# A change to a kernel

A Trainium2 kernel in Tile for eight cores. Each change is traced through the code before it is run; then its result is given, and at the end why.

## The inputs

From the reference program:

~~~python
D_MODEL = 2048
BATCH = 1
SEQ = 256
DEPTH = 1
GRID_W = 64
N_MEM = 256
HEAD_DIM = 128
NA_HEADS = 8
NA_WIN_ROWS = 8
NA_WIN_COLS = 16
SG_GROUPS = 4
SG_CHUNK = 128
MEM_HEADS = 4
D_NA = NA_HEADS * HEAD_DIM
D_SG = SG_GROUPS * HEAD_DIM
D_MEM = MEM_HEADS * HEAD_DIM
D_MIX = D_NA + D_SG + D_MEM
D_IN = 3 * D_NA + 2 * D_SG + D_MEM
D_FF = 5632
EPS = 1e-6
NEG_INF = -1e30
kernel_name = "hybrid_natten_gmlp_memxattn_macaron"
_drawn_inputs = setup_float32
def setup_float32(seed: int = 0) -> dict:
    key = jax.random.key(0)
    ks = jax.random.split(key, 32)
    L = DEPTH
    def nrm(k, shape, scale):
        return jax.random.normal(k, shape, jnp.float32) * scale
    def gain(k, shape):
        return 1.0 + 0.05 * jax.random.normal(k, shape, jnp.float32)
    return {
        "x": nrm(ks[0], (BATCH, SEQ, D_MODEL), 1.0),
        "mem": nrm(ks[1], (BATCH, N_MEM, D_MODEL), 1.0),
        "ffn1_norm_pre": gain(ks[2], (L, D_MODEL)),
        "ffn1_w_gate_up": nrm(ks[3], (L, D_MODEL, 2 * D_FF), D_MODEL ** -0.5),
        "ffn1_w_down": nrm(ks[4], (L, D_FF, D_MODEL), D_FF ** -0.5),
        "ffn1_norm_post": gain(ks[5], (L, D_MODEL)),
        "mix_norm_pre": gain(ks[6], (L, D_MODEL)),
        "mem_norm": gain(ks[7], (L, D_MODEL)),
        "w_in": nrm(ks[8], (L, D_MODEL, D_IN), D_MODEL ** -0.5),
        "w_mem_kv": nrm(ks[9], (L, D_MODEL, 2 * D_MEM), D_MODEL ** -0.5),
        "na_rpb": nrm(ks[10], (L, NA_HEADS, 2 * NA_WIN_ROWS - 1, 2 * NA_WIN_COLS - 1), 0.1),
        "sg_ln_gain": gain(ks[11], (L, SG_GROUPS, HEAD_DIM)),
        "sg_ln_bias": nrm(ks[12], (L, SG_GROUPS, HEAD_DIM), 0.02),
        "sg_w_spatial": nrm(ks[13], (L, SG_GROUPS, SG_CHUNK, SG_CHUNK), SG_CHUNK ** -0.5),
        "sg_b_spatial": nrm(ks[14], (L, SG_GROUPS, SG_CHUNK), 0.02),
        "out_norm_na": gain(ks[15], (L, D_NA)),
        "out_norm_sg": gain(ks[16], (L, D_SG)),
        "out_norm_mem": gain(ks[17], (L, D_MEM)),
        "w_out": nrm(ks[18], (L, D_MIX, D_MODEL), D_MIX ** -0.5),
        "mix_norm_post": gain(ks[19], (L, D_MODEL)),
        "ffn2_norm_pre": gain(ks[20], (L, D_MODEL)),
        "ffn2_w_gate_up": nrm(ks[21], (L, D_MODEL, 2 * D_FF), D_MODEL ** -0.5),
        "ffn2_w_down": nrm(ks[22], (L, D_FF, D_MODEL), D_FF ** -0.5),
        "ffn2_norm_post": gain(ks[23], (L, D_MODEL)),
        "final_norm": gain(ks[24], (L, D_MODEL)),
    }
def setup_float32(seed=0):
    import zlib
    import numpy as np
    out = dict(_drawn_inputs(seed))
    spreads = {}
    factors = {'sg_ln_gain': 3.228,
     'sg_ln_bias': 8.0,
     'sg_b_spatial': 8.0,
     'out_norm_sg': 3.215,
     'out_norm_mem': 3.365,
     'ffn2_norm_post': 3.634}
    for name, (base, spread) in spreads.items():
        noise = np.random.default_rng([zlib.crc32(name.encode()), seed]).standard_normal(out[name].shape)
        drawn = base * np.exp(spread * noise) if base else spread * noise
        out[name] = __import__('jax').numpy.asarray(drawn.astype(out[name].dtype))
    for name, factor in factors.items():
        out[name] = (out[name] * factor).astype(out[name].dtype)
    return out
def setup_inputs():
    return {k: jnp.asarray(v).astype(jnp.bfloat16) for k, v in setup_float32(0).items()}
~~~

## The kernel

This version passes the check below. Parts that the changes do not touch are left out, as marked.

~~~python
from concourse import bass, mybir
BF = mybir.dt.bfloat16
F32 = mybir.dt.float32
A = mybir.AluOpType
AF = mybir.ActivationFunctionType
AX = mybir.AxisListType
ALL = [list(range(8))]
D = 2048
KT = 16
EPS = 1e-6
NEG = -1e30
SCALE = 128 ** -0.5
def input_shard_spec():
    return {}
class K:
    def __init__(self, tc, ins, out):
        self.tc, self.nc, self.ins, self.out = tc, tc.nc, ins, out
# ... lines 18 to 44 left out
    def load(self, us, out, in_):
        self.loads.append((us, out, in_))
    def pull(self, us, after=None):
        while self.loads and us > 0:
            t, o, i = self.loads.pop(0)
            us -= t
            d = self.nc.sync.dma_start(out=o, in_=i)
            if after is not None:
                self.tc.add_manual_dep(d.ins, after.ins.name, mybir.DependencyInfo(
                    mybir.DependencyClass.Sync, mybir.DependencyReason.DATA), reason="load behind exchange")
                after = None
    def pull_all(self, tile):
        n = max([i + 1 for i, (_, o, _) in enumerate(self.loads) if o.tensor is tile[:].tensor], default=0)
        self.pull(sum(l[0] for l in self.loads[:n]) - 0.01 if n else 0)
    def load_x(self):
        nc, cp, q = self.nc, self.cp, self.nc.sync
        self.rows = cp.tile([16, 128], BF, name="rows")
        self.xin = [self.xp.tile([128, D], BF, name="xin") for _ in range(2)]
        q.dma_start(out=self.xin[0][:, 0:1024], in_=self.ins["x"][0, 0:128, 0:1024])
        q.dma_start(out=self.xin[0][:, 1024:2048], in_=self.ins["x"][0, 0:128, 1024:2048])
        q.dma_start(out=self.rows[0:16, :], in_=self.ins["ffn1_norm_pre"][0].rearrange("(k f) -> k f", f=128))
        self.load_x1()
    def load_x1(self):
        self.nc.sync.dma_start(out=self.xin[1][:], in_=self.ins["x"][0, 128:256, :])
    def load_small1(self):
        nc, cp, ins, pid, grp = self.nc, self.cp, self.ins, self.pid, self.grp
        q = nc.sync
        self.rows2 = cp.tile([64, 128], BF, name="rows2")
        nc.gpsimd.memset(self.rows2[:], 0.0)
        q.dma_start(out=self.rows2[0:16, :], in_=ins["mem_norm"][0].rearrange("(k f) -> k f", f=128))
        q.dma_start(out=self.rows2[32:33, :], in_=ins["out_norm_na"][0:1, bass.ds(pid * 128, 128)])
        q.dma_start(out=self.rows2[33:34, :], in_=ins["out_norm_sg"][0:1, bass.ds(grp * 128, 128)])
        q.dma_start(out=self.rows2[34:35, :], in_=ins["out_norm_mem"][0:1, bass.ds(grp * 128, 128)])
        self.xres = []
        for hf in range(2):
            t = cp.tile([128, 256], BF, name=f"xres{hf}")
            q.dma_start(out=t[:], in_=ins["x"][0, bass.ds(pid * 16 + hf * 128, 16), :].rearrange("t (c f) -> t c f", f=256))
            self.xres.append(t)
        self.g = {}
        self.load_gain("ffn1_norm_post")
        self.load_gain("mix_norm_pre")
# ... lines 86 to 103 stand in the diff
            t = cp.tile([128, 4, 64], BF, name=f"bmr{hf}")
# ... lines 105 to 111 stand in the diff
    def col_gains(self, rows, name):
        nc = self.nc
        n = rows.shape[0]
        ps = self.ptp.tile([128, n], BF, name="tp")
        nc.tensor.transpose(ps[:], rows[:], self.ident[0:n, 0:n])
        t = self.cp.tile([128, n], F32, name=name)
        nc.vector.tensor_copy(t[:], ps[:])
        return t
    def prep_late(self):
        nc, cp = self.nc, self.cp
        ps = self.ptp.tile([128, 128], BF, name="tp")
        nc.tensor.transpose(ps[:], self.wsr[:], self.ident[:])
        self.wsT = cp.tile([128, 128], BF, name="wsT")
        nc.scalar.copy(self.wsT[:], ps[:])
        self.bm = []
        for hf in range(2):
            psb = self.ptp.tile([128, 256], F32, name="tp")
            nc.tensor.matmul(psb[:], self.flip[:], self.bmr[hf][:].rearrange("p a b -> p (a b)"), start=True, stop=True)
            t = cp.tile([128, 4, 64], F32, name=f"bm{hf}")
            nc.scalar.copy(t[:].rearrange("p a b -> p (a b)"), psb[:])
            for rr in range(2):
                v = t[rr * 64:(rr + 1) * 64]
                nc.gpsimd.affine_select(out=v[:, :, 16:64], in_=v[:, :, 16:64], compare_op=A.is_gt, fill=NEG,
                                        base=8 - 16, pattern=[[0, 4], [-1, 48]], channel_multiplier=1)
                nc.gpsimd.affine_select(out=v[:, :, 0:48], in_=v[:, :, 0:48], compare_op=A.is_ge, fill=NEG,
                                        base=8, pattern=[[0, 4], [1, 48]], channel_multiplier=-1)
            self.bm.append(t)
    def rsqrt(self, dst, src, n=1):
        self.nc.gpsimd.tensor_tensor(out=dst, in0=src, in1=self.mhalf[:, 0:n], op=A.pow)
    def transpose_x(self, hf, xT, gcol):
        nc = self.nc
        x = self.xin[hf]
        for k4 in range(4):
            ps = self.pacc.tile([128, 4, 128], BF, name="acc")
# ... lines 146 to 169 left out
        ps = self.ptp.tile([128, 128], F32, name="tp")
# ... lines 171 to 186 left out
    def gu(self, wgu, xk, rbc, hT, hf):
        nc = self.nc
        bank = [self.pacc.tile([128, 4, 128], F32, name="acc") for _ in range(3)]
# ... lines 190 to 192 left out
        def mm(k, n):
# ... lines 194 to 208 left out
        t = self.sm.tile([128, 6, 128], F32, name="gt")
        t2 = self.sm.tile([128, 5, 128], F32, name="gt2")
        s = self.sm.tile([128, 6, 128], F32, name="gs")
        def scale(o, i, n):
# ... lines 213 to 222 left out
    def down(self, wd, hT, hf, sems):
        nc, cc = self.nc, self.cc
        wv = wd[:].rearrange("p j (c i f) -> p j i c f", c=8, i=2)
        recv = self.recv[hf]
        for i in range(2):
            part = self.bp.tile([128, 8, 128], BF, name="part", bufs=3)
            for q in range(2):
                ps = self.pacc.tile([128, 512], F32, name="acc")
                for j in range(6):
                    lo = 0 if j < 5 else 64
# ... lines 233 to 242 left out
                if q == 1:
                    inc = cc.remote_dma_broadcast_einops(recv[:, :, i, :], part[:], remote_sem=sems[i],
                                                         rearrange="R (S p) c f -> S (p c) R f")
                    cc.wait_inc(sems[i], inc, acquire=[recv[:, :, i, :]])
# ... lines 247 to 249 left out
        ps = self.ptp.tile([128, 1], F32, name="tp")
        for n, c in enumerate(cols):
            nc.tensor.matmul(ps[:], self.bd[:].rearrange("p a b -> p (a b)"), c, start=(n == 0), stop=(n == len(cols) - 1))
        t = self.sm.tile([128, 2], F32, name="rr", bufs=4)
# ... lines 254 to 260 left out
    def chain(self, src, gpost, gnext, hres, hresg, w, sems, dst, rdst, keep, final):
        nc, cc = self.nc, self.cc
        ss = self.sm.tile([128, 4], F32, name="css", bufs=2)
        fg = self.sm.tile([128, 256], F32, name="fg", bufs=2)
        kind, f = src
        for i in range(2):
            sl = slice(i * 128, i * 128 + 128)
            if kind == "sum":
                ps = self.pacc.tile([128, 128], F32, name="acc")
# ... lines 270 to 272 left out
            else:
                fi = f[:, sl]
            junk = self.sm.tile([128, 256], BF, name="junkc", bufs=2)
            nc.scalar.activation(junk[:, sl], fi, AF.Square, accum_out=ss[:, i:i + 1])
            nc.vector.tensor_tensor(out=fg[:, sl], in0=fi, in1=gpost[:, sl], op=A.mult)
        yield
        fgp = self.sm.tile([128, 256], F32, name="fgp", bufs=2)
        nc.vector.tensor_tensor(out=fgp[:], in0=fg[:], in1=gnext[:], op=A.mult)
        r = self.row_r([ss[:, 0:1], ss[:, 1:2]], w)
        h = self.cp.tile([128, 256], F32, name=keep, bufs=2)
        if final:
            hg = self.sm.tile([128, 256], F32, name="s", bufs=2)
        else:
            hg = self.sm.tile([128, 256], BF, name="hg", bufs=2)
        if not final:
            nc.vector.scalar_tensor_tensor(out=hg[:], in0=fgp[:], scalar=r, in1=hresg[:], op0=A.mult, op1=A.add)
        nc.vector.scalar_tensor_tensor(out=h[:], in0=fg[:], scalar=r, in1=hres[:], op0=A.mult, op1=A.add)
        if final:
            nc.vector.scalar_tensor_tensor(out=hg[:], in0=fgp[:], scalar=r, in1=hresg[:], op0=A.mult, op1=A.add)
        junk = self.sm.tile([128, 256], BF, name="junkc", bufs=2)
        yield
        if final:
            nc.scalar.activation(junk[:], h[:], AF.Square, accum_out=ss[:, 2:3])
            r2 = self.row_r([ss[:, 2:3]], 1.0)
            o = self.bp.tile([128, 256], BF, name="fin", bufs=2)
            nc.vector.tensor_scalar(out=o[:], in0=hg[:], scalar1=r2, scalar2=None, op0=A.mult)
            inc = cc.remote_dma_broadcast_einops(dst[:], o[:], remote_sem=sems[0], repeat="R p f -> S p R f")
            cc.wait_inc(sems[0], inc, acquire=[dst[:]])
            yield
            return
        snd = self.bp.tile([128, 16, 8, 2], BF, name="snd", bufs=2)
        for i in range(2):
            ps = self.ptp.tile([128, 16, 8], BF, name="tp")
            nc.tensor.transpose(ps[:].rearrange("p t c -> p (t c)"), hg[:, i * 128:(i + 1) * 128], self.ident[:])
# ... lines 307 to 313 stand in the diff
        nc.scalar.activation(junk[:], h[:], AF.Square, accum_out=ss[:, 2:3])
        yield
        r2 = self.row_r([ss[:, 2:3]], 1.0)
        m16 = self.sm.tile([128, 16], F32, name="m16", bufs=2)
        nc.vector.tensor_scalar(out=m16[:], in0=self.bd16[:], scalar1=r2, scalar2=None, op0=A.mult)
        yield
# ... lines 320 to 326 stand in the diff
        yield
    def load_mixer(self, parts):
        nc, pid, grp = self.nc, self.pid, self.grp
        w = self.ins["w_in"][0].rearrange("(k p) f -> p k f", p=128)
        if 0 in parts:
            self.win = self.wp.tile([128, 6, 16, 128], BF, name="win")
        offs = (pid * 128, pid * 128 + 1024, pid * 128 + 2048, grp * 128 + 3072, grp * 128 + 3584, grp * 128 + 4096)
        for s in parts:
            for k in range(0, 16, 4):
                self.load(0.73, self.win[:, s, k:k + 4], w[:, k:k + 4, bass.ds(offs[s], 128)])
    def load_mem(self):
        nc, grp = self.nc, self.grp
        wk = self.ins["w_mem_kv"][0].rearrange("(k p) f -> p k f", p=128)
        self.memx = []
        for hf in range(2):
            t = self.xp.tile([128, D], BF, name="xin")
            self.load(1.57, t[:], self.ins["mem"][0, hf * 128:(hf + 1) * 128, :])
            self.memx.append(t)
    def load_wkv(self):
        nc, grp = self.nc, self.grp
        wk = self.ins["w_mem_kv"][0].rearrange("(k p) f -> p k f", p=128)
        self.wkv = self.wp.tile([128, 2, 16, 128], BF, name="wkv")
        for s, off in enumerate((grp * 128, grp * 128 + 512)):
            for k in range(0, 16, 4):
                self.load(0.73, self.wkv[:, s, k:k + 4], wk[:, k:k + 4, bass.ds(off, 128)])
    def load_wout(self):
        nc, pid = self.nc, self.pid
        w = self.ins["w_out"][0].rearrange("(k p) f -> p k f", p=128)
        self.wout = self.wp.tile([128, 16, 256], BF, name="wout")
        for k in range(0, 16, 8):
            self.load(1.57, self.wout[:, k:k + 8], w[:, k:k + 8, bass.ds(pid * 256, 256)])
    def mem_norm(self):
        for hf in range(2):
            r = self.tok_r(self.memx[hf])
            self.nc.vector.tensor_scalar(out=self.memx[hf][:], in0=self.memx[hf][:], scalar1=r, scalar2=None, op0=A.mult)
    def mem_T(self):
        nc = self.nc
        self.memT = self.bp.tile([128, 16, 256], BF, name="xT")
        for hf in range(2):
            x = self.memx[hf]
            for k4 in range(4):
                ps = self.ptp.tile([128, 4, 128], BF, name="tp")
                for kk in range(4):
# ... lines 370 to 376 stand in the diff
        memT = self.memT
        self.kmT = self.cp.tile([128, 256], BF, name="kmT")
        self.vm = self.cp.tile([128, 2, 128], BF, name="vm")
        ps = self.pacc.tile([128, 256], F32, name="acc")
        for k in range(16):
            nc.tensor.matmul(ps[:], self.wkv[:, 0, k, :], memT[:, k, :], start=(k == 0), stop=(k == 15))
            if k % 4 == 3:
                yield
        nc.scalar.copy(self.kmT[:], ps[:])
        ps = self.pacc.tile([128, 2, 128], F32, name="acc")
        for m in range(2):
            for k in range(16):
                nc.tensor.matmul(ps[:, m, :], memT[:, k, m * 128:(m + 1) * 128], self.wkv[:, 1, k, :],
                                 start=(k == 0), stop=(k == 15))
                if k % 8 == 7:
                    yield
        nc.scalar.copy(self.vm[:], ps[:])
    def proj_na(self, hf):
        nc = self.nc
        xk = self.xn1[:, hf].rearrange("p r (t k) -> p k (r t)", k=16)
        rb = self.rn1[:, hf].rearrange("p r t -> p (r t)")
        ps = self.pacc.tile([128, 2, 128], F32, name="acc")
        for s in range(2):
            for k in range(16):
                nc.tensor.matmul(ps[:, s, :], self.win[:, s, k, :], xk[:, k, :], start=(k == 0), stop=(k == 15))
                if k % 8 == 7:
                    yield
        nc.vector.tensor_tensor(out=self.qkv[:, 0:2, hf, :], in0=ps[:], in1=rb.unsqueeze(1).broadcast_to([128, 2, 128]), op=A.mult)
        ps = self.pacc.tile([128, 128], F32, name="acc")
        for k in range(16):
            nc.tensor.matmul(ps[:], xk[:, k, :], self.win[:, 2, k, :], start=(k == 0), stop=(k == 15))
            if k == 7:
                yield
        nc.scalar.copy(self.qkv[:, 2, hf, :], ps[:])
# ... lines 411 to 417 stand in the diff
        self.rcol = self.sm.tile([128, 1], F32, name="rcol")
        j = self.sm.tile([128, 128], F32, name="dg")
        nc.vector.tensor_tensor_reduce(out=j[:], in0=self.rsel[:], in1=self.ident[:], scale=1.0, scalar=0.0,
                                       op0=A.mult, op1=A.add, accum_out=self.rcol[:])
    def proj_unit(self):
        nc = self.nc
        xk = self.xsel.rearrange("p (r t k) -> p k (r t)", k=16, r=8)
        ps = self.pacc.tile([128, 128], F32, name="acc")
        for k in range(16):
            nc.tensor.matmul(ps[:], self.win[:, 5, k, :], xk[:, k, :], start=(k == 0), stop=(k == 15))
            if k == 7:
                yield
        self.qm = self.sm.tile([128, 128], BF, name="qm")
        nc.vector.tensor_tensor(out=self.qm[:], in0=ps[:], in1=self.rsel[:], op=A.mult)
        yield
        self.gs = self.sm.tile([128, 6, 128], F32, name="gs")
        self.uv = self.gs[:, 4:6].rearrange("p a b -> p (a b)")
        ps = self.pacc.tile([128, 128], F32, name="acc")
        for k in range(16):
            nc.tensor.matmul(ps[:], xk[:, k, :], self.win[:, 4, k, :], start=(k == 0), stop=(k == 15))
            if k == 7:
                yield
        nc.scalar.activation(self.uv[:, 128:256], ps[:], AF.Copy, scale=self.rcol[:])
        yield
        ps = self.pacc.tile([128, 128], F32, name="acc")
        for k in range(16):
            nc.tensor.matmul(ps[:], self.win[:, 3, k, :], xk[:, k, :], start=(k == 0), stop=(k == 15))
            if k == 7:
                yield
        nc.vector.tensor_tensor(out=self.uv[:, 0:128], in0=ps[:], in1=self.rsel[:], op=A.mult)
        yield
    def attn(self, slot):
        nc = self.nc
        ps = self.pacc.tile([128, 256], F32, name="acc")
        s = self.sm.tile([128, 256], F32, name="s", bufs=2)
        if slot < 2:
            nc.tensor.matmul(ps[:], self.qkv[:, 0, slot, :], self.qkv[:, 1].rearrange("p a b -> p (a b)"), start=True, stop=True)
            nc.vector.scalar_tensor_tensor(out=s[:], in0=ps[:], scalar=SCALE, in1=self.bm[slot][:].rearrange("p a b -> p (a b)"),
                                           op0=A.mult, op1=A.add)
            v, gcol, src = self.qkv[:, 2], 32, s
        else:
            nc.tensor.matmul(ps[:], self.qm[:], self.kmT[:], start=True, stop=True)
            v, gcol, src = self.vm[:], 34, ps
        st = self.sm.tile([128, 4], F32, name="st", bufs=2)
        nc.vector.tensor_reduce(out=st[:, 0:1], in_=src[:], axis=AX.X, op=A.max, negate=True)
        sc = 1.0
        if slot == 3:
            nc.vector.tensor_scalar(out=st[:, 0:1], in0=st[:, 0:1], scalar1=SCALE, scalar2=None, op0=A.mult)
            sc = SCALE
        p = self.sm.tile([128, 256], BF, name="p", bufs=2)
        nc.scalar.activation(p[:], src[:], AF.Exp, bias=st[:, 0:1], scale=sc, accum_out=st[:, 1:2])
        nc.vector.reciprocal(st[:, 2:3], st[:, 1:2])
        pn = self.sm.tile([128, 256], BF, name="pn", bufs=2)
        if slot < 2:
            nc.vector.scalar_tensor_tensor(out=pn[:], in0=p[:], scalar=st[:, 2:3], in1=self.rn1[:].rearrange("p h r t -> p (h r t)"),
                                           op0=A.mult, op1=A.mult)
        else:
            nc.vector.tensor_scalar(out=pn[:], in0=p[:], scalar1=st[:, 2:3], scalar2=None, op0=A.mult)
        yield
        pst = self.ptp.tile([128, 2, 128], BF, name="tp")
        for m in range(2):
            nc.tensor.transpose(pst[:, m, :], pn[:, m * 128:(m + 1) * 128], self.ident[:])
        pT = self.sm.tile([128, 2, 128], BF, name="pT", bufs=2)
        nc.vector.tensor_copy(pT[:], pst[:])
        yield
        ps = self.pacc.tile([128, 128], F32, name="acc")
        for m in range(2):
            nc.tensor.matmul(ps[:], v[:, m, :], pT[:, m, :], start=(m == 0), stop=(m == 1))
        yield from self.emit_y(ps[:], gcol, slot)
    def emit_y(self, yT, gcol, slot):
        nc, cc = self.nc, self.cc
        self.evy = nc.vector.tensor_scalar(out=self.ysend[:, slot, :], in0=yT, scalar1=self.gcol2[:, gcol:gcol + 1], scalar2=None, op0=A.mult)
        sem = self.sem_y[slot]
        inc = cc.remote_dma_broadcast_einops(self.yall[:, :, slot, :], self.ysend[:, slot, :], remote_sem=sem,
                                             repeat="R p f -> S p R f")
        cc.wait_inc(sem, inc, acquire=[self.yall[:, :, slot, :]])
        sq = self.sm.tile([128, 128], BF, name="sq", bufs=2)
        nc.scalar.activation(sq[:], yT, AF.Square)
# ... lines 496 to 571 stand in the diff
    def run(self):
        nc, tc, ins, cc = self.nc, self.tc, self.ins, self.cc
        pid = nc.partition_id()
        self.pid = pid
        self.grp = pid // 2
        self.half = pid % 2
        with tc.manual_schedule():
            self.body()
    def body(self):
        nc, tc, ins, cc = self.nc, self.tc, self.ins, self.cc
        s = iter(cc.sems)
# ... lines 583 to 589 stand in the diff
        self.load_x()
        self.consts()
        wgu1 = self.load_gu(ins["ffn1_w_gate_up"], True)
        wd1 = self.load_wd(ins["ffn1_w_down"])
        self.pull(99)
        gcol = self.col_gains(self.rows, "gcol")
        xT = self.bp.tile([128, 16, 256], BF, name="xT")
        self.transpose_x(0, xT, gcol)
        self.transpose_x(1, xT, gcol)
        rx = self.cp.tile([128, 2, 128], F32, name="rx")
        hT = self.bp.tile([128, 6, 256], BF, name="hT")
        ga = self.gu(wgu1, lambda k: xT[:, k, 0:128], rx[:, 0], hT, 0)
        gb = self.gu(wgu1, lambda k: xT[:, k, 128:256], rx[:, 1], hT, 1)
        rr = [self.tok_r(self.xin[hf]) for hf in range(2)]
        for k in range(12):
            take(ga, 1)
            take(gb, 1)
# ... lines 607 to 614 stand in the diff
        self.load_wout()
        take(ga)
        take(gb)
        wgu2 = self.load_gu(ins["ffn2_w_gate_up"], False)
        nc.scalar.preload_act_table_set("exp_and_others")
        hres = self.xres
        hresg = [self.pre_res(hres[hf], self.g["mix_norm_pre"]) for hf in range(2)]
        def ch1(hf):
            return self.chain(("sum", self.recv[hf]), self.g["ffn1_norm_post"], self.g["mix_norm_pre"], hres[hf], hresg[hf], 0.5,
                              sem_c[hf], self.xn1[:, hf], self.rn1[:, hf], "h1", False)
        da, db, ca, cb = self.down(wd1, hT, 0, sem_d[0]), self.down(wd1, hT, 1, sem_d[1]), ch1(0), ch1(1)
# ... lines 626 to 635 stand in the diff
        self.pull(1.4, self.ev)
# ... lines 637 to 729 stand in the diff
            return self.chain(("sum", self.recv[hf]), self.g["ffn2_norm_post"], self.g["final_norm"], h2[hf], hresg[hf], 0.5,
# ... lines 731 to 743 stand in the diff
def take(gen, n=10 ** 9):
    for _ in range(n):
        if next(gen, gen) is gen:
            return
def kernel(tc, ins, outs):
    k = K(tc, ins, outs[0])
    with tc.sbuf_pool(name="cp", bufs=1) as k.cp, tc.sbuf_pool(name="wp", bufs=1) as k.wp, \
            tc.sbuf_pool(name="xp", bufs=2) as k.xp, tc.sbuf_pool(name="bp", bufs=1) as k.bp, \
            tc.sbuf_pool(name="sm", bufs=1) as k.sm, tc.sbuf_pool(name="rp", bufs=1) as rp, \
            tc.psum_pool(name="pacc", bufs=6) as k.pacc, tc.psum_pool(name="ptp", bufs=2) as k.ptp:
        k.recv = [rp.tile([128, 8, 2, 128], BF, name=f"recv{i}") for i in range(2)]
        k.xn1 = rp.tile([128, 2, 8, 256], BF, name="xn1")
        k.xn2 = [k.xn1[:, 0], k.xn1[:, 1]]
# ... lines 757 to 766 stand in the diff
~~~

## The check

Each version is built for the chip and then run in the instruction-level simulator with its race detector on. The run must end, and the outputs must be finite and agree with the reference within bounds. A version can fail by a data race, a semaphore race, a deadlock, NaN or inf, wrong values, a read of memory that it has not written, or a refusal by the build. The simulator fills memory that was never written with NaN and refuses most reads of bytes that still belong to an earlier tile. Tile gives a tile its slot at its first write; tiles of one tag take their slots in the order in which the code first writes them, while other ready work may be reordered; a deadlock over slots is found when the kernel is built. The race detector takes semaphore waits and drains, with what follows from them, as order. Queue order serves between TensorE's matmuls and transposes, except in the row-tile case below; on another engine it does not order a compute instruction's write after an earlier compute instruction's read, whatever the distance. It also counts as data races, when nothing orders them, two engines on one PSUM bank and 32-partition quadrant, reads included; two matmuls from different row tiles of one tiling mode into one bank and quadrant; and two Pool instructions in which different Q7 cores both read or both write the same 16 partitions, the cores being counted from each operand's start partition. A wait on an engine's compute instruction covers its earlier compute instructions. Most reads of SBUF or PSUM bytes last written under another tensor's name are refused, padding included.

## Change 1, to the kernel above

~~~diff
--- before.py
+++ after.py
@@ -86,18 +86,17 @@
     def load_gain(self, n):
         t = self.cp.tile([128, 256], BF, name="g_" + n)
         a = self.ins[n][0, 0:1]
-        self.nc.sync.dma_start(out=t[:], in_=bass.AP(a.tensor, 0, [[0, 16], [256, 8], [1, 256]]))
+        self.load(0.2, t[:], bass.AP(a.tensor, 0, [[0, 16], [256, 8], [1, 256]]))
         self.g[n] = t
     def load_small2(self):
         nc, cp, ins, pid, grp = self.nc, self.cp, self.ins, self.pid, self.grp
-        q = nc.sync
         self.lng = cp.tile([128, 128], BF, name="lng")
         self.lnb = cp.tile([128, 128], BF, name="lnb")
         self.bsb = cp.tile([128, 128], BF, name="bsb")
         self.wsr = cp.tile([128, 128], BF, name="wsr")
         for t, n in ((self.lng, "sg_ln_gain"), (self.lnb, "sg_ln_bias"), (self.bsb, "sg_b_spatial")):
-            q.dma_start(out=t[:], in_=ins[n][0, bass.ds(grp, 1), :].broadcast_to([128, 128]))
-        q.dma_start(out=self.wsr[:], in_=ins["sg_w_spatial"][0, bass.ds(grp, 1), :, :].rearrange("o p q -> (o p) q"))
+            self.load(0.18, t[:], ins[n][0, bass.ds(grp, 1), :].broadcast_to([128, 128]))
+        self.load(0.18, self.wsr[:], ins["sg_w_spatial"][0, bass.ds(grp, 1), :, :].rearrange("o p q -> (o p) q"))
         self.bmr = []
         a = ins["na_rpb"][0, bass.ds(pid, 1), 0:1, 0:1]
         for hf in range(2):
@@ -105,7 +104,7 @@
             for rr in range(2):
                 r = hf * 2 + rr
                 src = bass.AP(a.tensor, a.offset + ((7 - r) * 31 - 48), [[1, 64], [31, 4], [1, 64]])
-                q.dma_start(out=t[rr * 64:(rr + 1) * 64], in_=src)
+                self.load(0.18, t[rr * 64:(rr + 1) * 64], src)
             self.bmr.append(t)
         for n in ("mix_norm_post", "ffn2_norm_pre", "ffn2_norm_post", "final_norm"):
             self.load_gain(n)
@@ -307,7 +306,7 @@
             if i == 0:
                 nc.scalar.copy(snd[:, :, :, i], ps[:])
             else:
-                self.ev = nc.vector.tensor_copy(snd[:, :, :, i], ps[:])
+                nc.vector.tensor_copy(snd[:, :, :, i], ps[:])
         inc = cc.remote_dma_broadcast_einops(dst[:], snd[:].rearrange("p t c i -> p (t c i)"), remote_sem=sems[0],
                                              repeat="R p f -> S p R f")
         cc.wait_inc(sems[0], inc, acquire=[dst[:]])
@@ -320,7 +319,7 @@
         ps = self.ptp.tile([128, 16], F32, name="tp")
         nc.tensor.matmul(ps[:], self.ones128[:], m16[:], start=True, stop=True)
         r16 = self.bp.tile([128, 16], F32, name="r16", bufs=2)
-        nc.vector.tensor_copy(r16[:], ps[:])
+        self.ev = nc.vector.tensor_copy(r16[:], ps[:])
         inc = cc.remote_dma_broadcast_einops(rdst, r16[:], remote_sem=sems[1], repeat="R p f -> S p R f")
         cc.wait_inc(sems[1], inc, acquire=[rdst])
         self.hout = h
@@ -370,7 +369,12 @@
                     k = k4 * 4 + kk
                     nc.tensor.transpose(ps[:, kk, :], x[:, k * 128:(k + 1) * 128], self.ident[:])
                 o = self.memT[:, k4 * 4:k4 * 4 + 4, hf * 128:(hf + 1) * 128]
-                nc.vector.tensor_tensor(out=o, in0=ps[:], in1=self.gcol2[:, k4 * 4:k4 * 4 + 4].unsqueeze(2).broadcast_to([128, 4, 128]), op=A.mult)
+                if k4 % 2 == 0:
+                    nc.vector.tensor_tensor(out=o, in0=ps[:], in1=self.gcol2[:, k4 * 4:k4 * 4 + 4].unsqueeze(2).broadcast_to([128, 4, 128]), op=A.mult)
+                else:
+                    for kk in range(4):
+                        k = k4 * 4 + kk
+                        nc.scalar.activation(o[:, kk, :], ps[:, kk, :], AF.Copy, scale=self.gcol2[:, k:k + 1])
                 yield
     def mem_kv(self):
         nc = self.nc
@@ -411,7 +415,7 @@
         yield
     def select_unit(self):
         nc = self.nc
-        self.xsel = self.bp.tile([128, 16, 256], BF, name="xT")[:, 0:8].rearrange("p a b -> p (a b)")
+        self.xsel = self.xp.tile([128, D], BF, name="xin")[:]
         nc.vector.tensor_copy(self.xsel[:], self.xn1[:, bass.ds(self.half, 1)].rearrange("p o r f -> p (o r f)"))
         self.rsel = self.sm.tile([128, 128], F32, name="rsel")
         nc.vector.tensor_copy(self.rsel[:], self.rn1[:, bass.ds(self.half, 1)].rearrange("p o r t -> p (o r t)"))
@@ -496,76 +500,85 @@
         yield
         ps = self.ptp.tile([128, 1], F32, name="tp")
         nc.tensor.matmul(ps[:], sq[:], self.ones[:], start=True, stop=True)
-        nc.vector.tensor_copy(self.sst[:, slot:slot + 1], ps[:])
-        yield
-    def spatial(self):
-        nc = self.nc
-        x = self.uv
+        c = (0, 1, 3, 2)[slot]
+        nc.vector.tensor_copy(self.sst[:, c:c + 1], ps[:])
+        yield
+    def gelu2(self, o, x, n):
+        nc = self.nc
         c0 = (2 / 3.141592653589793) ** 0.5
-        tt = self.sm.tile([128, 6, 128], F32, name="gt")
-        a, b, c = [tt[:, 2 * n:2 * n + 2].rearrange("p a b -> p (a b)") for n in range(3)]
+        a, b, c, th = [self.gt[:, n, :] for n in range(4)]
         nc.scalar.activation(a, x, AF.Square)
         nc.vector.tensor_scalar(out=b, in0=a, scalar1=c0 * 0.044715, scalar2=c0, op0=A.mult, op1=A.add)
         nc.vector.tensor_tensor(out=c, in0=b, in1=x, op=A.mult)
-        th, y2 = [self.gs[:, 2 * n:2 * n + 2].rearrange("p a b -> p (a b)") for n in range(2)]
         nc.scalar.activation(th, c, AF.Tanh)
-        nc.vector.scalar_tensor_tensor(out=y2, in0=th, scalar=1.0, in1=x, op0=A.add, op1=A.mult)
+        nc.vector.scalar_tensor_tensor(out=o, in0=th, scalar=1.0, in1=x, op0=A.add, op1=A.mult)
+    def spatial_v(self):
+        nc = self.nc
+        self.gt = self.sm.tile([128, 6, 128], F32, name="gt")
+        y2 = self.gs[:, 2, :]
+        self.gelu2(y2, self.uv[:, 128:256], 0)
         bs = self.sm.tile([128, 6], F32, name="bs")
-        nc.vector.bn_stats(bs[:], y2[:, 128:256])
+        nc.vector.bn_stats(bs[:], y2)
         mv = self.sm.tile([128, 4], F32, name="mv")
         nc.vector.bn_aggr(mv[:, 0:2], bs[:])
         nc.vector.tensor_scalar(out=mv[:, 2:3], in0=mv[:, 1:2], scalar1=4 * EPS, scalar2=None, op0=A.add)
         self.rsqrt(mv[:, 3:4], mv[:, 2:3])
         v1 = self.sm.tile([128, 128], F32, name="v1")
-        nc.vector.tensor_scalar(out=v1[:], in0=y2[:, 128:256], scalar1=mv[:, 0:1], scalar2=mv[:, 3:4], op0=A.subtract, op1=A.mult)
+        nc.vector.tensor_scalar(out=v1[:], in0=y2, scalar1=mv[:, 0:1], scalar2=mv[:, 3:4], op0=A.subtract, op1=A.mult)
         v2 = self.sm.tile([128, 128], F32, name="v2")
         nc.vector.tensor_tensor(out=v2[:], in0=v1[:], in1=self.lng[:], op=A.mult)
-        vn = self.sm.tile([128, 128], BF, name="vn")
-        nc.vector.tensor_tensor(out=vn[:], in0=v2[:], in1=self.lnb[:], op=A.add)
-        yield
+        self.vn = self.sm.tile([128, 128], BF, name="vn")
+        nc.vector.tensor_tensor(out=self.vn[:], in0=v2[:], in1=self.lnb[:], op=A.add)
+    def spatial_u(self):
+        self.gelu2(self.gs[:, 3, :], self.uv[:, 0:128], 0)
+    def spatial(self):
+        nc = self.nc
         psm = self.pacc.tile([128, 128], F32, name="acc")
-        nc.tensor.matmul(psm[:], vn[:], self.wsT[:], start=True, stop=True)
+        nc.tensor.matmul(psm[:], self.vn[:], self.wsT[:], start=True, stop=True)
         mx = self.sm.tile([128, 128], F32, name="v1")
         nc.vector.tensor_tensor(out=mx[:], in0=psm[:], in1=self.bsb[:], op=A.add)
         ysg = self.sm.tile([128, 128], F32, name="v2")
-        nc.vector.scalar_tensor_tensor(out=ysg[:], in0=mx[:], scalar=0.5, in1=y2[:, 0:128], op0=A.mult, op1=A.mult)
+        nc.vector.scalar_tensor_tensor(out=ysg[:], in0=mx[:], scalar=0.5, in1=self.gs[:, 3, :], op0=A.mult, op1=A.mult)
         yield from self.emit_y(ysg[:], 33, 2)
-    def send_ss(self):
+    def send_ss(self, lo):
         nc, cc = self.nc, self.cc
-        inc = cc.remote_dma_broadcast_einops(self.ssall[:], self.sst[:], remote_sem=self.sem_ss, repeat="R p f -> S p R f")
-        cc.wait_inc(self.sem_ss, inc, acquire=[self.ssall[:]])
-    def branch_r(self, hf):
-        nc = self.nc
-        t = self.sm.tile([128, 8], F32, name=f"br{hf}")
-        v = self.ssall[:].rearrange("p (g n) s -> p s n g", n=2)
-        nc.vector.tensor_reduce(out=t[:, 0:1], in_=self.ssall[:, :, hf], axis=AX.X, op=A.add)
-        nc.vector.tensor_reduce(out=t[:, 1:3], in_=v[:, 2:4, hf, :], axis=AX.X, op=A.add)
-        nc.vector.tensor_scalar(out=t[:, 3:4], in0=t[:, 0:1], scalar1=1.0 / 1024, scalar2=EPS, op0=A.mult, op1=A.add)
-        nc.vector.tensor_scalar(out=t[:, 4:6], in0=t[:, 1:3], scalar1=1.0 / 512, scalar2=EPS, op0=A.mult, op1=A.add)
-        r = self.sm.tile([128, 3], F32, name=f"brr{hf}")
-        self.rsqrt(r[:], t[:, 3:6], 3)
-        return r
-    def out_half(self, hf, r, sem):
+        sl = slice(0, 3) if lo == 0 else slice(3, 4)
+        dst = self.ssall[lo > 0]
+        inc = cc.remote_dma_broadcast_einops(dst[:], self.sst[:, sl], remote_sem=self.sem_ss[lo > 0], repeat="R p f -> S p R f")
+        cc.wait_inc(self.sem_ss[lo > 0], inc, acquire=[dst[:]])
+    def branch_r(self):
+        nc = self.nc
+        t = self.sm.tile([128, 8], F32, name="br0")
+        nc.vector.tensor_reduce(out=t[:, 0:2], in_=self.ssall[0][:, :, 0:2].rearrange("p r s -> p s r"), axis=AX.X, op=A.add)
+        nc.vector.tensor_reduce(out=t[:, 2:4], in_=self.ssall[0][:, :, 2].rearrange("p (g n) -> p n g", n=2), axis=AX.X, op=A.add)
+        nc.vector.tensor_scalar(out=t[:, 4:6], in0=t[:, 0:2], scalar1=1.0 / 1024, scalar2=EPS, op0=A.mult, op1=A.add)
+        nc.vector.tensor_scalar(out=t[:, 6:8], in0=t[:, 2:4], scalar1=1.0 / 512, scalar2=EPS, op0=A.mult, op1=A.add)
+        self.rb = self.sm.tile([128, 4], F32, name="brr0")
+        self.rsqrt(self.rb[:], t[:, 4:8], 4)
+    def branch_r_sg(self):
+        nc = self.nc
+        t = self.sm.tile([128, 4], F32, name="br1")
+        nc.vector.tensor_reduce(out=t[:, 0:2], in_=self.ssall[1][:, :, 0].rearrange("p (g n) -> p n g", n=2), axis=AX.X, op=A.add)
+        nc.vector.tensor_scalar(out=t[:, 2:4], in0=t[:, 0:2], scalar1=1.0 / 512, scalar2=EPS, op0=A.mult, op1=A.add)
+        self.rs = self.sm.tile([128, 2], F32, name="brr1")
+        self.rsqrt(self.rs[:], t[:, 2:4], 2)
+    def out_mm(self, hf, slot):
+        nc = self.nc
+        ps = self.pacc.tile([128, 256], F32, name="acc")
+        if slot == 0:
+            for h in range(8):
+                nc.tensor.matmul(ps[:], self.yall[:, h, hf, :], self.wout[:, h, :], start=(h == 0), stop=(h == 7))
+        else:
+            for g in range(4):
+                nc.tensor.matmul(ps[:], self.yall[:, 2 * g + hf, slot, :], self.wout[:, 4 * slot + g, :], start=(g == 0), stop=(g == 3))
+        return ps
+    def out_send(self, hf, t1, ps, sem):
         nc, cc = self.nc, self.cc
-        ps0 = self.pacc.tile([128, 256], F32, name="acc")
-        ps1 = self.pacc.tile([128, 256], F32, name="acc")
-        ps2 = self.pacc.tile([128, 256], F32, name="acc")
-        for h in range(8):
-            nc.tensor.matmul(ps0[:], self.yall[:, h, hf, :], self.wout[:, h, :], start=(h == 0), stop=(h == 7))
-        for b in range(2):
-            o = ps1[:] if b == 0 else ps2[:]
-            for g in range(4):
-                nc.tensor.matmul(o, self.yall[:, 2 * g + hf, 2 + b, :], self.wout[:, 8 + 4 * b + g, :], start=(g == 0), stop=(g == 3))
-        t0 = self.sm.tile([128, 256], F32, name="s", bufs=2)
-        nc.scalar.activation(t0[:], ps0[:], AF.Copy, scale=r[:, 0:1])
-        t1 = self.sm.tile([128, 256], F32, name="s", bufs=2)
-        nc.vector.scalar_tensor_tensor(out=t1[:], in0=ps1[:], scalar=r[:, 1:2], in1=t0[:], op0=A.mult, op1=A.add)
-        o = self.bp.tile([128, 256], BF, name="osnd")
-        self.evo = nc.vector.scalar_tensor_tensor(out=o[:], in0=ps2[:], scalar=r[:, 2:3], in1=t1[:], op0=A.mult, op1=A.add)
+        o = self.bp.tile([128, 256], BF, name="fin", bufs=2)
+        self.ev = nc.vector.scalar_tensor_tensor(out=o[:], in0=ps[:], scalar=self.rs[:, hf:hf + 1], in1=t1[:], op0=A.mult, op1=A.add)
         dst = self.orecv[hf]
         inc = cc.remote_dma_broadcast_einops(dst[:], o[:], remote_sem=sem, rearrange="R (S p) f -> S (p R) f")
         cc.wait_inc(sem, inc, acquire=[dst[:]])
-        yield
     def store(self, hf):
         v = self.out[0, hf * 128:hf * 128 + 128, :].rearrange("(r t) (c f) -> (t c) r f", r=8, c=8)
         self.nc.sync.dma_start(out=v, in_=self.gat[hf][:])
@@ -583,7 +596,7 @@
         sem_d = [[next(s), next(s)] for _ in range(4)]
         sem_c = [[next(s), next(s)] for _ in range(6)]
         self.sem_y = [next(s) for _ in range(4)]
-        self.sem_ss = next(s)
+        self.sem_ss = [next(s), next(s)]
         sem_o = [next(s), next(s)]
         self.loads = []
         nc.scalar.preload_act_table_set("silu_and_others")
@@ -607,8 +620,10 @@
             if k in (7, 9):
                 self.bcast_r(rr[k // 9], rx[:, k // 9])
         self.load_small1()
+        self.pull(99)
         self.load_mixer((0, 1, 2))
         self.pull(2.0)
+        self.load_small2()
         self.load_mem()
         self.load_wkv()
         self.load_mixer((5, 4, 3))
@@ -626,10 +641,11 @@
         self.qkv = self.cp.tile([128, 3, 2, 128], BF, name="qkv")
         self.ysend = self.bp.tile([128, 4, 128], BF, name="ysend")
         self.sst = self.bp.tile([128, 4], F32, name="sst")
+        self.gcol2 = self.col_gains(self.rows2, "gcol2")
         take(da, 4)
-        self.pull(2.6, self.ev)
+        self.pull(2.8, self.ev)
         take(da)
-        self.pull(2.6, self.ev)
+        self.pull(4.3, self.ev)
         take(db, 3)
         take(ca, 1)
         take(db, 1)
@@ -637,93 +653,104 @@
         take(ca, 1)
         take(db, 1)
         take(ca, 1)
-        self.pull(1.4, self.ev)
         take(db, 1)
         take(ca, 1)
         take(db, 1)
         take(ca)
         h1a = self.hout
+        self.pull(3, self.ev)
         take(db)
-        self.pull(3.6, self.ev)
+        self.pull(5, self.ev)
         wd2 = self.load_wd(ins["ffn2_w_down"])
-        pa = self.proj_na(0)
+        pa, pb, mk, mt, pu = self.proj_na(0), self.proj_na(1), self.mem_kv(), self.mem_T(), self.proj_unit()
+        self.pull_all(self.memx[1])
+        self.mem_norm()
         take(cb, 1)
         take(pa, 1)
         take(cb, 1)
         take(pa, 2)
         take(cb, 1)
-        self.pull(6, self.ev)
-        self.load_small2()
         take(pa, 1)
         take(cb, 1)
         take(pa, 1)
         take(cb)
         h1b = self.hout
+        hs = [h1a, h1b]
         take(pa)
-        self.gcol2 = self.col_gains(self.rows2, "gcol2")
-        self.pull_all(self.memx[1])
-        self.mem_norm()
-        take(self.mem_T())
-        hs = [h1a, h1b]
-        take(self.proj_na(1))
+        self.pull(7, self.ev)
+        self.pull_all(self.wkv)
+        take(mt)
+        self.prep_late()
+        take(mk, 4)
         self.select_unit()
-        self.prep_late()
-        self.pull_all(self.wkv)
-        take(self.mem_kv())
+        take(pb)
+        na0, na1, mm = self.attn(0), self.attn(1), self.attn(3)
         self.pull_all(self.win)
-        na0, na1 = self.attn(0), self.attn(1)
-        pu = self.proj_unit()
         take(na0, 1)
         take(na1, 1)
-        take(pu, 3)
+        take(mk)
         take(na0, 1)
-        take(pu, 1)
         take(na1, 1)
+        take(pu, 2)
+        take(mm, 1)
         take(na0, 1)
-        self.pull(6, self.evy)
+        take(na1, 1)
         take(pu, 2)
-        mm = self.attn(3)
+        self.spatial_v()
+        self.pull(2, self.evy)
         take(mm, 1)
-        take(na1, 1)
         take(na0)
         take(na1)
+        take(mm, 1)
+        self.pull(2, self.evy)
         take(pu)
+        self.spatial_u()
+        take(mm)
+        self.send_ss(0)
         sp = self.spatial()
         take(sp, 1)
-        take(mm)
+        self.pull_all(self.wout)
+        self.pull(2, self.evy)
         take(sp)
-        self.send_ss()
-        self.pull(4, self.evy)
+        self.send_ss(1)
         nc.scalar.preload_act_table_set("silu_and_others")
         hresg = [self.pre_res(hs[hf], self.g["ffn2_norm_pre"]) for hf in range(2)]
-        r = [self.branch_r(hf) for hf in range(2)]
+        self.branch_r()
+        self.branch_r_sg()
+        t1 = []
+        for hf in range(2):
+            ps0 = self.out_mm(hf, 0)
+            ps3 = self.out_mm(hf, 3)
+            t0 = self.sm.tile([128, 256], F32, name="s", bufs=2)
+            nc.scalar.activation(t0[:], ps0[:], AF.Copy, scale=self.rb[:, hf:hf + 1])
+            t = self.sm.tile([128, 256], F32, name="fg", bufs=2)
+            nc.vector.scalar_tensor_tensor(out=t[:], in0=ps3[:], scalar=self.rb[:, 2 + hf:3 + hf], in1=t0[:], op0=A.mult, op1=A.add)
+            t1.append(t)
+        for hf in range(2):
+            self.out_send(hf, t1[hf], self.out_mm(hf, 2), sem_o[hf])
+        self.pull(4, self.ev)
         def ch2(hf):
             return self.chain(("sb", self.orecv[hf]), self.g["mix_norm_post"], self.g["ffn2_norm_pre"], hs[hf], hresg[hf], 1.0,
                               sem_c[2 + hf], self.xn2[hf], self.rn2[:, hf], "h2", False)
-        self.pull_all(self.wout)
-        take(self.out_half(0, r[0], sem_o[0]))
-        take(self.out_half(1, r[1], sem_o[1]))
-        self.pull(2, self.evo)
         ca, cb = ch2(0), ch2(1)
         take(ca, 2)
-        take(cb, 1)
+        take(cb, 2)
         take(ca, 1)
         take(cb, 1)
         take(ca, 1)
         take(cb, 1)
-        self.pull(99, self.ev)
         take(ca)
         h2a = self.hout
+        take(cb)
+        h2 = [h2a, self.hout]
+        self.pull(99, self.ev)
         hT2 = self.bp.tile([128, 6, 256], BF, name="hT")
         xk = [x[:].rearrange("p r (t k) -> p k (r t)", k=16) for x in self.xn2]
         ga, gb = [self.gu(wgu2, lambda k, hf=hf: xk[hf][:, k, :], self.rn2[:, hf].rearrange("p r t -> p (r t)"), hT2, hf) for hf in range(2)]
-        self.pull_all(wgu2)
-        take(ga, 1)
-        take(cb, 1)
-        take(ga, 1)
-        take(cb)
-        h2 = [h2a, self.hout]
         hresg = [self.pre_res(h2[hf], self.g["final_norm"]) for hf in range(2)]
+        for k in range(12):
+            take(ga, 1)
+            take(gb, 1)
         take(ga)
         take(gb)
         def ch3(hf):
@@ -731,13 +758,12 @@
                               sem_c[4 + hf], self.gat[hf], None, "h1", True)
         take(self.down(wd2, hT2, 0, sem_d[2]))
         db, ca = self.down(wd2, hT2, 1, sem_d[3]), ch3(0)
-        take(db, 4)
+        take(db, 3)
         take(ca, 1)
-        take(db, 1)
+        take(db, 2)
         take(ca, 1)
-        take(db, 1)
+        take(db)
         take(ca)
-        take(db)
         self.store(0)
         take(ch3(1))
         self.store(1)
@@ -757,10 +783,10 @@
         k.rn1 = rp.tile([128, 2, 8, 16], F32, name="rn1")
         k.rn2 = rp.tile([128, 2, 8, 16], F32, name="rn2")
         k.yall = rp.tile([128, 8, 4, 128], BF, name="yall")
-        k.ssall = rp.tile([128, 8, 4], F32, name="ssall")
+        k.ssall = [rp.tile([128, 8, 3], F32, name="ssall0"), rp.tile([128, 8, 1], F32, name="ssall1")]
         k.orecv = [rp.tile([128, 256], BF, name=f"orecv{i}") for i in range(2)]
         yf = k.yall[:].rearrange("p r s f -> p (r s f)")
         k.gat = [yf[:, i * 2048:(i + 1) * 2048].rearrange("p (r f) -> p r f", r=8) for i in range(2)]
-        outs_ = [t[:] for t in (*k.recv, k.xn1, k.rn1, k.rn2, k.yall, k.ssall, *k.orecv)]
-        with tc.collective(replica_groups=ALL, shared_outs=outs_, sems=28) as k.cc:
+        outs_ = [t[:] for t in (*k.recv, k.xn1, k.rn1, k.rn2, k.yall, *k.ssall, *k.orecv)]
+        with tc.collective(replica_groups=ALL, shared_outs=outs_, sems=30) as k.cc:
             k.run()
~~~

### Trace

1. Hunks in order.
- `load_gain`, `load_small2`: DMAs of `g_*`, `lng`, `lnb`, `bsb`, `wsr`, `bmr` become entries in `self.loads`.
- `chain`: `self.ev` moves to the `r16` copy.
- `mem_T`: odd `k4` evacuated by ScalarE from a "tp" tile.
- `select_unit`: `xsel` moves from tag "xT" to "xin".
- `emit_y`: `sst` column `(0,1,3,2)[slot]`; `spatial` split into `gelu2`, `spatial_v`, `spatial_u`, `spatial` on "gt", "gs".
- `send_ss(lo)`, `branch_r`, `branch_r_sg`, `out_mm`, `out_send`: two `ssall` tiles, two `sem_ss`, tags "acc", "s", "fg", "fin".
- `body`: new pulls and interleaving; `sems=30`.

2. Is each queued load issued before its first reader? Queue costs after `load_small1`'s `pull(99)`: win 0-2 8.76, small2 2.24, mem 3.14, wkv 5.84, win 5,4,3 8.76, wout 3.14, then wgu2, wd2. Pulls before `pa`: 2.0 issues 3 entries, 2.8 issues 4, 4.3 issues the last 5 win entries plus `lng`, `lnb`, `bsb`, `wsr`. So win 0-2 is complete. `self.pull(1.4, self.ev)` issues four `bmr` loads (0.72) and four gains (0.8). `pull(3)` takes both `memx`, and `pull(5)` takes 7 wkv entries. `pull_all(self.wkv)`, `pull_all(self.win)` and `pull_all(self.wout)` precede `mk`, `pu` and `out_mm`. `pull(99, self.ev)` precedes `ga`, covering wgu2 and wd2. The FFN1 gains go out in the new `pull(99)`, before `pre_res`. Every reader follows its load.

3. Does an early load wait on a slot held by later work? `memx` takes the two "xin" slots; `xin` is last read by `transpose_x` and `tok_r`, both far earlier. wd2 is queued after `take(db)`, behind the last read of wd1. wgu2 sits behind wout and is reached only at `pull_all(self.wout)` or later, long after FFN1's `gu`. `xsel` is the fifth "xin" tile and needs `memx[0]` released, which `take(mt)` does before `select_unit`. `memT` keeps "xT" alone while `mk` is open, which closes the cycle the old tag would have made.

4. ScalarE in `mem_T`. For `k4` = 1, 3 only ScalarE reads `ps`; for 0, 2 only VectorE; each is its own "tp" tile, padded to a bank. `scale=self.gcol2[:, k:k+1]` is fp32, k = 4..7 and 12..15, `mem_norm` columns. bf16 reads of PSUM are legal per the Trainium skill, "PSUM — Partial Sum Buffer". `gcol2` is written before `take(da, 4)`, after `rows2`'s direct DMAs.

5. "acc" slots, six. `take(mk, 4)` stops at k=15 of the K group, holding one bank across `take(pb)`, which uses two in turn. `na0`, `na1` score banks are read in the same step. `take(mk)` finishes `kmT`, `vm` before `take(mm, 1)`. After the third `na` steps and `mm`'s third, three output banks have already been read by the `ysend` write and `Square`. `pu` yields six times: 2 gives `qm`, 2 more gives `uv[:,128:256]`, read by `spatial_v`; `take(pu)` gives `uv[:,0:128]` before `spatial_u`. Never near six live.

6. Tags "p", "pn", "pT", "sq", "st", two slots each. `mm`'s `p`, `pn` are third; `na0`'s `pn` was transposed earlier. `mm`'s `pT` is written after both `na` PV matmuls. `sq`: na0 and na1 write; `take(mm, 1)` (transpose step) has none; `take(na0)`, `take(na1)` consume; then `mm` writes `sq`. `sp`'s `sq` comes after `take(mm)`. No slot waits on later code.

7. `gelu2`: `a, b, c, th` are `gt[:,0..3]`; output `gs[:,2]` for v, `gs[:,3]` for u; `uv` is `gs[:,4:6]`. The comprehension's `n` shadows the argument harmlessly. `spatial_u` rewrites `gt[:,0]` on ScalarE after VectorE read it, and `gt[:,1]` likewise: tracked tile dependencies across engines. On VectorE, `c` is rewritten after ScalarE's Tanh read; `th` rewritten after VectorE's read; each within one tracked tile. `mx` ("v1") and `ysg` ("v2") reuse slots whose readers sit in `spatial_v`. The factor 2 is still met by `4 * EPS` and `scalar=0.5`.

8. `sst` columns: slot 0→0, 1→1, 3→`(0,1,3,2)[3]`=2, 2→3. `send_ss(0)` sends 0:3 after `take(na0)`, `take(na1)`, `take(mm)`; all three written. `send_ss(1)` sends column 3 after `take(sp)`. `self.ssall[lo > 0]` indexes with a bool, valid Python. `branch_r`: `t[:,0:2]` sums 8 ranks per half, /1024; `t[:,2:4]` sums column 2 over g per n, rank = 2g+n, /512: mem. `rb[hf]` is NA, `rb[2+hf]` mem, `rs[hf]` sg. `rsqrt(..., 4)` reads `mhalf[:, 0:4]`; the earlier maximum printed is 3, and `mhalf`'s shape is in left-out lines.

9. `out_mm`: slot 3 uses `wout[:, 12+g]`, slot 2 `wout[:, 8+g]`, matching old `8 + 4*b + g`. `ps3` scales by `rb[2+hf]`, slot 2 by `rs`. At most two new banks per half in each loop. `t` takes both "fg" slots, read in `out_send` before `ch2` writes `fg`. `o` uses "fin" with the same shape and `bufs=2`; the final `fin` tiles come much later. Values agree.

10. Semaphores: 8+12+4+2+2 = 28 drawn of 30; each has one send and one `wait_inc`. Old count 27 of 28 agrees. Whether 30 is allowed is not printed.

11. Cross-core reuse. `xn2` aliases `xn1`: peers write it in `ch2`, which needs `orecv` from every core, each sent after that core's `out_mm`, which follows `wait_inc` on `yall` slots; own reads of `xn1` (pa, pb, `xsel`) feed `ysend`, then `sst`, `rs`, `o`. Ordered. `recv[0]` is rewritten in FFN2 after `xn2` arrives from all. `gat` aliases `yall`: written in `ch3`, after every core's sends following its `out_send` reads. `rn1` is read by `pn`, never rewritten.

12. `hresg`: `pre_res` for FFN2's gain follows the last `ch1` reads; the final one still follows `take(cb)`. In `gu`, `ga` and `gb` interleave 3+3 "acc" banks, six, the form FFN1 has; tags "gt", "gs" are free after `spatial`. The evacuation lines are left out. Final part: `take(db, 3)`, `ca` 1, `db` 2, `ca` 1, `take(db)`: `ca`'s two banks are read in its first step, so `down` finds slots.

13. Manual dependencies on `self.ev`/`self.evy`: each names an instruction already traced, and no such instruction needs the load it holds back: `pull(4, self.ev)` names the second `o` write, with wout already issued. At `pull(1.4)`, `self.ev` now comes from `down`'s left-out lines, earlier still. SBUF shrinks by "osnd".

14. Weighing. No printed line yields a certain fault. The riskiest new accesses are `mhalf[:, 0:4]` in `branch_r`, whose width is unseen (a build refusal if 3), and `xsel` in an "xin" slot, closed by `take(mt)` before `self.select_unit()`. The forecast is a pass.

Verdict before the run: it passes the check (chance of passing: 66 in 100).

### Result

The version passed the check.

## Why change 1 passed

A near version deadlocked:

~~~text
concourse.bass_interp.DeadlockException: Deadlock detected!
Tile xT_1150 (needed by I-1151, InstTensorCopy from kernel.py::419) is waiting for a slot of tag 'xT' (without tag= or offset=, a tile's tag is its name) of pool 'bp' (bufs=1); all of that tag's slots are held by xT_1034.
If the tiles on a line above must be live at the same time, raise bufs= for their tag or give some of them another tag.
Core 0, ins I-1153, InstTensorCopy from kernel.py::421 deadlocked waiting for instruction I-1151, InstTensorCopy from kernel.py::419 to start in instruction I-1153
[cut]
~~~

From that version to this one:

~~~diff
--- before.py
+++ after.py
@@ -416,5 +416,5 @@
     def select_unit(self):
         nc = self.nc
-        self.xsel = self.bp.tile([128, 16, 256], BF, name="xT")[:, 0:8].rearrange("p a b -> p (a b)")
+        self.xsel = self.xp.tile([128, D], BF, name="xin")[:]
         nc.vector.tensor_copy(self.xsel[:], self.xn1[:, bass.ds(self.half, 1)].rearrange("p o r f -> p (o r f)"))
         self.rsel = self.sm.tile([128, 128], F32, name="rsel")
~~~

The easiest place to break was the slot of `xsel`. The rule comes from the message: without `tag=` or `offset=`, a tile's tag is its name, and tag "xT" of `bp` has one slot. `memT` holds it until the last V matmul in `take(mk)`.

In the near version `select_unit` asked for "xT" after `take(mk, 4)`. I-1151, the VectorE copy into `xsel`, waited for the slot held by xT_1034, which is `memT`, the "xT" tile written just before `xsel`. I-1153, the `rsel` copy at line 421, waited for I-1151 to start. The rest of the cycle is cut from the message but follows from the code. `pb`'s VectorE write of `qkv[:, 0:2, hf, :]` queues behind the stalled copy, `na0`'s score matmul needs it, and the V matmuls that release `memT` come after that matmul on TensorE. A slot deadlock found while building gives no program.

The starting kernel had the same "xT" line. There only `prep_late` and `mem_kv` followed `select_unit` before `memT` was freed, and neither uses VectorE.

`self.xp.tile([128, D], BF, name="xin")` keeps this version right. The "xin" slots hold `memx`, last read by the transposes in `take(mt)`, which precedes `select_unit`. This version was not run on a chip.

The trace in hindsight. The forecast was right. Step 3 decided it, without spelling out the cycle.

False steps:
- Step 3, "reached only at `pull_all(self.wout)` or later": the first `pull(2, self.evy)` issues both wout entries (0.43 remains after one), so the second reaches wgu2, still after FFN1's `gu`.
- Step 7, "`gt[:,1]` likewise … across engines": `b` is written and read on VectorE alone.
- Step 10, "each has one send": the final chains use only `sems[0]`, so 26 of 28 are used.
- Step 13, "`self.ev` now comes from `down`'s left-out lines, earlier still": at the remaining `pull(1.4, self.ev)` `ca` has run only its first step, before either line in `chain` that sets `self.ev`, so the move in `chain` does not affect this pull.

The pass settles `mhalf[:, 0:4]` and `sems=30`. Left-out lines underlay wgu2 and wd2 in steps 2 and 3, `gu` in step 12 and `self.ev` in step 13.

To carry over. When a manually scheduled Tile kernel is re-interleaved, find for each tile of a one-slot tag the last reader of the previous holder. Check that nothing ahead of that reader depends on work queued behind the new tile's first write on the same engine.
